# A change to a kernel

A Trainium2 kernel in raw Bass. Each change is traced through the code before it is run; then its result is given, and at the end why.

## The inputs

From the reference program:

~~~python
D_MODEL = 1024
BATCH = 1
SEQ = 2048
DEPTH = 1
DEC_BATCH = 8
DEC_SEQ = 8
PAST_LEN = 8192
PAGE_SIZE = 128
MIX_WIDTH = D_MODEL
ATT_WIDTH = MIX_WIDTH // 2
HEAD_DIM = 64
N_HEADS = ATT_WIDTH // HEAD_DIM
POOL_WIDTH = MIX_WIDTH - ATT_WIDTH
POOL_WINDOWS = (2, 4, 8, 16)
N_POOL_GROUPS = len(POOL_WINDOWS)
POOL_GROUP_DIM = POOL_WIDTH // N_POOL_GROUPS
MAX_WINDOW = max(POOL_WINDOWS)
IN_WIDTH = 3 * ATT_WIDTH + N_HEADS + POOL_WIDTH
D_FF = ((8 * D_MODEL // 3 + 127) // 128) * 128
CONV_WIDTH = 3
Q_BLOCK = 128
LN_EPS = 1e-5
ATTN_SCALE = HEAD_DIM ** -0.5
ALPHA = (2 * DEPTH) ** 0.25
BETA = (8 * DEPTH) ** -0.25
FORGET_BIAS_MIN = 3.0
FORGET_BIAS_MAX = 10.0
FORGET_W_SCALE = 0.1
NEG_INF = -1e30
kernel_name = "hymba_fox_pool_convffn_step"
~~~

The reference program's inputs, by name, type and shape:

~~~text
x_prompt: float32 [1, 2048, 1024]
x_sample: float32 [8, 8, 1024]
cache_k: float32 [1, 640, 128, 8, 64]
cache_v: float32 [1, 640, 128, 8, 64]
cache_logf: float32 [1, 640, 128, 8]
state_pool: float32 [1, 8, 15, 512]
state_conv: float32 [1, 8, 2, 5632]
page_table: int32 [8, 64]
w_in: float32 [1, 1024, 2056]
b_f: float32 [1, 8]
w_pool: float32 [1, 4, 128, 128]
pool_scale: float32 [1, 512]
w_out: float32 [1, 1024, 1024]
ln1_g: float32 [1, 1024]
ln1_b: float32 [1, 1024]
w_up: float32 [1, 1024, 5632]
b_up: float32 [1, 5632]
w_conv: float32 [1, 3, 5632]
b_conv: float32 [1, 5632]
w_down: float32 [1, 2816, 1024]
ln2_g: float32 [1, 1024]
ln2_b: float32 [1, 1024]
~~~

## The kernel

This version passes the check below. Parts that the changes do not touch are left out, as marked.

~~~python
from contextlib import ExitStack
import numpy as np
import concourse.bass as bass
from concourse import mybir
F32 = mybir.dt.float32
BF16 = mybir.dt.bfloat16
F32R = mybir.dt.float32r
I32 = mybir.dt.int32
ALU = mybir.AluOpType
ACT = mybir.ActivationFunctionType
AXX = mybir.AxisListType.X
P = 128
D = 1024
DC = D // P
SEQ = 2048
NB, NT = 8, 8
S = NB * NT
# ... lines 18 to 23 left out
IW = 3 * AW + H + PW
UO = 3 * AW + H
FF = 2816
FC = FF // P
PAGE = 128
NPG = 64
# ... lines 30 to 32 left out
ALPHA = 2.0 ** 0.25
EPS = 1e-5
NEG = -1e30
TB = 512
# ... lines 37 to 42 left out
    def sb(self, name, shape, dt=F32):
        return self.ctx.enter_context(self.nc.sbuf_tensor(f"{self.tag}_{name}", shape, dt))
    def ps(self, name, shape, dt=F32):
        return self.ctx.enter_context(self.nc.psum_tensor(f"{self.tag}_ps_{name}", shape, dt))
    def sem(self, name):
        self.sems.append(self.nc.alloc_semaphore(name=f"{self.tag}_{name}"))
        return self.sems[-1]
# ... lines 50 to 55 left out
        self.eng, self.sem, self.base, self.n = eng, sem, 0, 0
# ... lines 57 to 62 left out
def stage_project(nc, io, sc, persist):
    NG = 5
    GC = [412, 412, 412, 412, 408]
    GO = [sum(GC[:g]) for g in range(NG)]
    assert sum(GC) == IW
    NT1 = TILES + 1
    BANKS = 3
# ... lines 70 to 79 left out
    with ExitStack() as ctx:
        m = Mem(nc, ctx, "A")
        ident, fgate, uTs = persist["ident"], persist["fgate"], persist["uTs"]
        w_hi, w_lo = m.sb("w_hi", [P, DC, IW], F32R), m.sb("w_lo", [P, DC, IW], F32R)
        xin = m.sb("xin", [P, D])
# ... lines 85 to 90 left out
        ps_x = m.ps("x", [P, 2, 512])
# ... lines 92 to 94 left out
        raw_in = [m.sem(f"raw_in{c}") for c in range(DC)]
        w_hi_done, w_lo_done = m.sem("w_hi_done"), m.sem("w_lo_done")
        x_in, st_in = m.sem("x_in"), m.sem("st_in")
        x_turned, x_hi_done, x_lo_done = m.sem("x_turned"), m.sem("x_hi_done"), m.sem("x_lo_done")
# ... lines 99 to 106 left out
        def _(sp):
# ... lines 108 to 147 left out
            for b in range(NB):
                sp.dma_start(io["pool_sample"][b, MAXW - 1 - NT:MAXW - 1, :],
                             samp[b * NT:(b + 1) * NT, UO:IW]).then_inc(st_done, 16)
# ... lines 151 to 156 left out
        def _(pe):
            def x_transposes(t):
                pe.wait_ge(x_in, 16 * (t + 1))
                if t:
                    pe.wait_ge(x_lo_done, t)
# ... lines 162 to 164 left out
                last.then_inc(x_turned, 1)
            def project(t, g):
                k = NG * t + g
                if g == 0:
                    pe.wait_ge(x_lo_done, t + 1)
# ... lines 170 to 173 left out
                out, cols = ps_p[:, k % BANKS, 0:GC[g]], slice(GO[g], GO[g] + GC[g])
# ... lines 175 to 220 left out
        def _(act):
            def x_out(t):
                act.wait_ge(x_turned, t + 1)
                if t >= 2:
                    act.wait_ge(proj, NG * (t - 1))
                nc.scalar.copy(x_hi[:, t % 2, :, :].rearrange("p c t -> p (c t)"),
                               ps_x[:, :, :].rearrange("p a b -> p (a b)")).then_inc(x_hi_done, 1)
            def out(t, g):
# ... lines 229 to 232 left out
                nc.scalar.copy(prow[:, t % 2, GO[g]:GO[g] + GC[g]], ps_p[:, k % BANKS, 0:GC[g]]).then_inc(p_act, 1)
            def turned_out(t):
# ... lines 235 to 240 left out
                nc.scalar.copy(ut[:, :, :].rearrange("p c t -> p (c t)"), ps_t[:, 2, :]).then_inc(hi_out, 1)
            x_out(0)
            for c in range(DC):
                act.wait_ge(raw_in[c], 16)
                nc.scalar.copy(w_hi[:, c, :], prow[:, c % 2, :]).then_inc(w_hi_done, 1)
# ... lines 246 to 254 left out
        def _(dve):
            def x_rest(t):
                dve.wait_ge(x_hi_done, t + 1)
                nc.vector.tensor_tensor(x_lo[:, t % 2, :, :].rearrange("p c t -> p (c t)"),
                                        ps_x[:, :, :].rearrange("p a b -> p (a b)"),
                                        x_hi[:, t % 2, :, :].rearrange("p c t -> p (c t)").bitcast(F32),
                                        ALU.subtract).then_inc(x_lo_done, 1)
# ... lines 262 to 319 left out
def stage_gates_pool(nc, io, sc, persist):
    with ExitStack() as ctx:
# ... lines 322 to 328 left out
        before = m.sb("before", [P, P])
# ... lines 330 to 359 left out
        def _(sp):
# ... lines 361 to 372 left out
            sp.dma_start(io["logf_sample"], lfv[0:S, TILES, :]).then_inc(stored, 16)
# ... lines 374 to 378 left out
            for g in range(G):
# ... lines 380 to 382 left out
                sp.dma_start(sc["poolT"][TILES, :, g, 0:S], mixed[:, g % 2, SEQ:]).then_inc(mix_stored[g % 2], 16)
# ... lines 384 to 387 left out
        def _(dve):
# ... lines 389 to 405 left out
            nc.vector.tensor_scalar(css[:, :], ps_s[0:S, P:P + H], -1.0 / SCALE, None, ALU.mult).then_inc(cs_ready, 1)
# ... lines 407 to 415 left out
            for g in range(G):
# ... lines 417 to 420 left out
                src, srcs = uT[:, g, :], uTs[:, g, :, :]
                for k in range(g + 1):
                    sh = 1 << k
                    dst, dsts = (wa, sa) if k % 2 == 0 else (wb, sb_)
# ... lines 425 to 428 left out
                    src, srcs = dst[:, :], dsts[:, :, :]
# ... lines 430 to 465 left out
def stage_attention(nc, io, sc, persist):
# ... lines 467 to 514 left out
    with ExitStack() as ctx:
# ... lines 516 to 524 left out
        both = m.sb("both", [P, HD])
# ... lines 526 to 534 left out
        t_done, hi_done, t_free, pv_done = m.sem("t_done"), m.sem("hi_done"), m.sem("t_free"), m.sem("pv_done")
# ... lines 536 to 539 left out
        def _(sp):
            sp.dma_start(both[0:HD, :], io["c_ident"][0:HD, 0:HD]).then_inc(c_in, 16)
            sp.dma_start(both[HD:P, :], io["c_ident"][0:HD, 0:HD]).then_inc(c_in, 16)
            for h in range(H):
# ... lines 544 to 548 left out
                for dst, a in ((qs[0:HD, par, :], 0), (qs[HD:P, par, :], 1), (ks[0:HD, par, :], 2),
                               (ks[HD:P, par, :], 2), (q2[0:HD, par, :], 0), (k2[0:HD, par, :], 3)):
                    sp.dma_start(dst.bitcast(F32), sc["qk"][a, c, rows, :]).then_inc(head_in[par], 16)
# ... lines 552 to 557 left out
        def _(pe):
            def logits(n, r, j):
# ... lines 560 to 563 left out
                cols = slice(q * P, (q + 1) * P)
# ... lines 565 to 627 left out
        def _(dve):
# ... lines 629 to 644 left out
            def rest(i):
                o = skip(i) * P
                dve.wait_ge(hi_done, i + 1)
# ... lines 648 to 675 left out
        def _(act):
# ... lines 677 to 686 left out
            def high(i):
# ... lines 688 to 691 left out
                nc.scalar.copy(p_hi[:, i % PBUF, o:512], ps_t[:, tick_of[i] % 3, o:512]).then_inc(hi_done, 1)
            def o_out(n):
# ... lines 694 to 696 left out
                nc.scalar.copy(oT[:, n % 2, :], ps_o[:, :]).then_inc(o_copied, 1)
# ... lines 698 to 743 left out
def stage_mix_prompt(nc, io, sc, persist):
    with ExitStack() as ctx:
        m = Mem(nc, ctx, "Dp")
        ident, att = persist["ident"], persist["att"]
        raw = m.sb("raw", [P, 2, D])
        w_hi, w_lo = m.sb("w_hi", [P, DC, D], F32R), m.sb("w_lo", [P, DC, D], F32R)
        gain, shift = m.sb("gain", [P, D]), m.sb("shift", [P, D])
        norm = Norm(nc, m, gain, shift)
        xin = m.sb("xin", [P, 2, D])
# ... lines 753 to 757 left out
        ps_y = m.ps("y", [P, 2, 2, 512])
        ps_r = m.ps("r", [P, 2, 512])
        raw_in = [m.sem(f"raw_in{c}") for c in range(DC)]
        w_hi_done, w_lo_done, g_in = m.sem("w_hi_done"), m.sem("w_lo_done"), m.sem("g_in")
        x_in = [m.sem("x_in0"), m.sem("x_in1")]
# ... lines 763 to 770 left out
        def _(sp):
            def load(t):
# ... lines 773 to 778 left out
                sp.dma_start(xin[:, par, :], io["x_prompt"][0, t * P:(t + 1) * P, :]).then_inc(x_in[par], 16)
            for c in range(DC):
                if c >= 2:
                    sp.wait_ge(w_lo_done, c - 1)
                sp.dma_start(raw[:, c % 2, :], io["w_out"][0, c * P:(c + 1) * P, :]).then_inc(raw_in[c], 16)
# ... lines 784 to 791 left out
        def _(pe):
# ... lines 793 to 806 left out
            def products(t, h, c):
                out, cols = ps_y[:, t % 2, h, :], slice(h * 512, (h + 1) * 512)
# ... lines 809 to 837 left out
        def _(act):
            def split_w(c):
                act.wait_ge(raw_in[c], 16)
                nc.scalar.copy(w_hi[:, c, :], raw[:, c % 2, :]).then_inc(w_hi_done, 1)
            def att_high(t):
# ... lines 843 to 845 left out
                nc.scalar.copy(e_hi[:, t % 2, 0:AC, :].rearrange("p c t -> p (c t)"), ps_a[:, t % 2, :]).then_inc(a_hi, 1)
            def pool_high(t):
# ... lines 848 to 850 left out
                nc.scalar.copy(e_hi[:, t % 2, AC:DC, :], pin[:, t % 2, :, :]).then_inc(p_hi, 1)
# ... lines 852 to 878 left out
        def _(dve):
# ... lines 880 to 890 left out
            for t in range(TILES):
# ... lines 892 to 895 left out
                dve.wait_ge(x_in[par], 16 * (t // 2) + 16)
# ... lines 897 to 918 left out
def stage_prepare(nc, io, sc, persist):
    with ExitStack() as ctx:
# ... lines 921 to 955 left out
        def _(sp):
            for dst, name in ((sel[:, :, :], "c_seln"), (nmask[:, :], "c_nmask"), (rowmask[:, :], "c_rowmask"),
                              (later[:, :], "c_later"), (latep[:, :], "c_latep"), (ids[:, :], "page_rows")):
                sp.dma_start(dst, io[name]).then_inc(cin, 16)
# ... lines 960 to 1097 left out
def stage_ffn_decode(nc, io, sc, persist):
    N, TPB, ST, RAW, UN, PARTS = TB, TB // P, 2, 3, NPG // 4, NPG // 4 + 1
# ... lines 1100 to 1137 left out
    with ExitStack() as ctx:
# ... lines 1139 to 1144 left out
        raw = m.sb("raw", [P, RAW, D])
        w_hi, w_lo = m.sb("w_hi", [P, 4, 512], F32R), m.sb("w_lo", [P, 4, 512], F32R)
        coef = m.sb("coef", [P, FC, 2, 5])
        h = m.sb("h", [P, 2, 2 + N])
        cv = m.sb("cv", [P, 2, N])
        g = m.sb("g", [P, FC, N])
        g_hi, g_lo = m.sb("g_hi", [P, 3, ST * P], F32R), m.sb("g_lo", [P, 3, ST * P], F32R)
        hist = m.sb("hist", [P, FC, 2, 2])
        ps_u = m.ps("u", [P, 2, 512])
        ps_y = m.ps("y", [P, ST, 2, 512])
# ... lines 1155 to 1170 left out
        g_in, coef_in, x_in, r_in, cin = m.sem("g_in"), m.sem("coef_in"), m.sem("x_in"), m.sem("r_in"), m.sem("cin")
        raw_in = [m.sem(f"raw_in{i}") for i in range(RAW)]
        hi_done, lo_done, w_used = m.sem("hi_done"), m.sem("lo_done"), m.sem("w_used")
        x_hi_done, x_lo_done = m.sem("x_hi_done"), m.sem("x_lo_done")
        up_out, halos, tails, tap0, taps = m.sem("up_out"), m.sem("halos"), m.sem("tails"), m.sem("tap0"), m.sem("taps")
        gelu_done, prod_done, chain = m.sem("gelu_done"), m.sem("prod_done"), m.sem("chain")
        g_hi_done, g_lo_done = m.sem("g_hi_done"), m.sem("g_lo_done")
# ... lines 1178 to 1199 left out
        def _(sp):
            def load_w(unit):
                b, i = unit // UNITS, unit % UNITS
                if unit >= RAW:
                    sp.wait_ge(lo_done, 2 * (unit - RAW) + 2)
                src = io["w_up_t"][i // 2, :, i % 2, :, :].rearrange("p c k -> p (c k)") if i < 2 * FC else \
                    io["w_down"][0, (i - 2 * FC) % FC * P:((i - 2 * FC) % FC + 1) * P, :]
                sp.dma_start(raw[:, unit % RAW, :], src).then_inc(raw_in[unit % RAW], 16)
            def load_x(b):
                if b:
                    sp.wait_ge(w_used, HB * (b - 1) + UPH)
                for k in range(TPB):
                    sp.dma_start(x_lo[:, :, k * P:(k + 1) * P].bitcast(F32), sc["x1T"][TPB * b + k]).then_inc(x_in, 16)
# ... lines 1213 to 1217 left out
            def load_k(half):
# ... lines 1219 to 1221 left out
                if half >= KR:
                    sp.wait_ge(k_turned, half - KR + 1)
                for j in range(2):
                    sp.dma_start(kin[:, half % KR, j, :], io["cache_k"][ds(pages[j], 1), :, :].rearrange("a t c -> (a t) c"))\
                        .then_inc(k_in[half % KR], 16)
            def load_bias(pair):
# ... lines 1228 to 1230 left out
                cols = (s % 2) * NPG * 32 + u * P
                sp.dma_start(wT[:, pair % 2, :], sc["wT"][s // 2, :, cols:cols + 2 * P]).then_inc(wT_in[pair % 2], 16)
# ... lines 1233 to 1244 left out
            for dst, name in ((sel[:, :, :], "c_sel"), (lsel[:, :, :], "c_lsel"), (osel[:, :, :], "c_osel"), (ids[:, :], "page_ids")):
                sp.dma_start(dst, io[name]).then_inc(cin, 16)
# ... lines 1247 to 1256 left out
            for q in range(NQ):
                b, i, f, gv, hf = where(q)
# ... lines 1259 to 1285 left out
        def _(pe):
            def product(out, a_hi, a_lo, b_hi, b_lo, first, last):
                nc.tensor.matmul(out, a_hi, b_hi, start=first, stop=False)
                nc.tensor.matmul(out, a_hi, b_lo, start=False, stop=False)
                return nc.tensor.matmul(out, a_lo, b_hi, start=False, stop=last)
            def up_half(q, b, f, gv, hf):
                e = 2 * (FC * b + f) + gv
                if f == 0 and gv == 0 and hf == 0:
                    pe.wait_ge(x_lo_done, DC // 2 * (b + 1))
                pe.wait_ge(lo_done, q + 1)
                if hf == 0 and e >= 2:
                    pe.wait_ge(up_out, e - 1)
                for k in range(DC // 2):
                    c, cols = DC // 2 * hf + k, slice(k * P, (k + 1) * P)
# ... lines 1300 to 1302 left out
            def down_half(q, b, k, hf):
                f, G, dk = k % FC, sweep_of(q), SWEEPS * FC * b + k
                pe.wait_ge(lo_done, q + 1)
                if hf == 0:
                    pe.wait_ge(g_lo_done, dk + 1)
# ... lines 1308 to 1392 left out
            for q in range(NQ):
                b, i, f, gv, hf = where(q)
# ... lines 1395 to 1411 left out
        def _(act):
            def high(q):
                unit = q // 2
                if q % 2 == 0:
                    act.wait_ge(raw_in[unit % RAW], 16 * (unit // RAW + 1))
                if q >= 4:
                    act.wait_ge(w_used, q - 3)
                nc.scalar.copy(w_hi[:, q % 4, :], raw[:, unit % RAW, q % 2 * 512:(q % 2 + 1) * 512]).then_inc(hi_done, 1)
            def round_x(b, c):
                if c == 0:
                    act.wait_ge(x_in, 16 * TPB * (b + 1))
                nc.scalar.copy(x_hi[:, c:c + 2, :], x_lo[:, c:c + 2, :].bitcast(F32)).then_inc(x_hi_done, 1)
            def round_g(dk):
# ... lines 1425 to 1430 left out
                nc.scalar.copy(g_hi[:, dk % 3, :], g[:, f, w * ST * P:(w + 1) * ST * P]).then_inc(g_hi_done, 1)
            def up_done(q, b, f, gv):
                nf = FC * b + f
                e = 2 * nf + gv
                if gv == 0:
                    act.wait_ge(taps, 2 * nf)
                    act.wait_ge(tails, nf)
                    nc.scalar.copy(h[:, :, 0:2], hist[:, f, :, :]).then_inc(halos, 1)
                act.wait_ge(w_used, q + 1)
                nc.scalar.activation(h[:, gv, 2:2 + N], ps_u[:, gv, :], ACT.Identity, bias=coef[:, f, gv, 0:1]).then_inc(up_out, 1)
# ... lines 1441 to 1443 left out
                nc.scalar.activation(cv[:, gv, :], h[:, gv, 0:N], ACT.Identity, bias=coef[:, f, gv, 4:5],
                                     scale=coef[:, f, gv, 1:2]).then_inc(tap0, 1)
                if gv == 1:
                    nc.scalar.copy(hist[:, f, :, :], h[:, :, N:N + 2]).then_inc(tails, 1)
                    act.wait_ge(taps, 2 * nf + 1)
                    nc.scalar.activation(cv[:, 0, :], cv[:, 0, :], ACT.Gelu_apprx_tanh).then_inc(gelu_done, 1)
            def copy_logits(s, u):
# ... lines 1451 to 1455 left out
                nc.scalar.copy(logits[:, :, u * P:(u + 1) * P], ps_s.rearrange("p (s k) -> p s k", s=2)).then_inc(s_copied, 1)
# ... lines 1457 to 1480 left out
            for q in range(NQ):
                b, i, f, gv, hf = where(q)
# ... lines 1483 to 1509 left out
        def _(dve):
            links, norm_links = Link(dve, chain), Link(dve, norm.chain)
            def low(q):
                dve.wait_ge(hi_done, q + 1)
                nc.vector.tensor_tensor(w_lo[:, q % 4, :], raw[:, q // 2 % RAW, q % 2 * 512:(q % 2 + 1) * 512],
                                        w_hi[:, q % 4, :].bitcast(F32), ALU.subtract).then_inc(lo_done, 1)
            def rest_of_x(b, c):
                dve.wait_ge(x_hi_done, DC // 2 * b + c // 2 + 1)
                rest = x_lo[:, c:c + 2, :]
                nc.vector.tensor_tensor(rest, rest.bitcast(F32), x_hi[:, c:c + 2, :].bitcast(F32), ALU.subtract)\
                    .then_inc(x_lo_done, 1)
            def rest_of_g(dk):
# ... lines 1522 to 1524 left out
                nc.vector.tensor_tensor(g_lo[:, dk % 3, :], g[:, f, w * ST * P:(w + 1) * ST * P],
                                        g_hi[:, dk % 3, :].bitcast(F32), ALU.subtract).then_inc(g_lo_done, 1)
            def conv(b, f, gv):
                e = 2 * (FC * b + f) + gv
                dve.wait_ge(tap0, e + 1)
                links(nc.vector.scalar_tensor_tensor(cv[:, gv, :], h[:, gv, 1:1 + N], coef[:, f, gv, 2:3], cv[:, gv, :],
                                                     ALU.mult, ALU.add))
                nc.vector.scalar_tensor_tensor(cv[:, gv, :], h[:, gv, 2:2 + N], coef[:, f, gv, 3:4], cv[:, gv, :],
                                               ALU.mult, ALU.add).then_inc(taps, 1)
            def gate(b, f):
                nf = FC * b + f
                dve.wait_ge(gelu_done, nf + 1)
                dve.wait_ge(taps, 2 * nf + 2)
                if b:
                    dve.wait_ge(g_lo_done, SWEEPS * FC * b)
                nc.vector.tensor_tensor(g[:, f, :], cv[:, 0, :], cv[:, 1, :], ALU.mult).then_inc(prod_done, 1)
            def residual(q):
                G = sweep_of(q)
                dve.wait_ge(r_in, 16 * ST * (G + 1))
                for hf in range(2):
                    dve.wait_ge(w_used, q + hf)
                    for i in range(ST):
                        cols = r[:, i, hf * 512:(hf + 1) * 512]
                        nc.vector.scalar_tensor_tensor(cols, cols, ALPHA, ps_y[:, i, hf, :], ALU.mult, ALU.add).then_inc(y_read, 1)
# ... lines 1549 to 1554 left out
            def turn_k(n):
                for half in (2 * n, 2 * n + 1):
                    dve.wait_ge(k_in[half % KR], 32 * (half // KR + 1))
                    if n:
                        dve.wait_ge(s_done, n)
                    nc.vector.transpose(kt[:, :, half % 2 * 64:(half % 2 + 1) * 64].rearrange("p f (j t) -> p j f t", j=2),
                                        kin[:, half % KR, :, :].rearrange("p j (f t) -> p j f t", t=32)).then_inc(k_turned, 1)
# ... lines 1562 to 1586 left out
            def between(s, x):
                if x == 1:
# ... lines 1589 to 1598 left out
                    if s < NB:
# ... lines 1600 to 1604 left out
                        nc.vector.tensor_copy(mxe[0:2, :].rearrange("s (h b q) -> s h b q", h=4, b=4),
                                              mxb[:, :].rearrange("s (h q) -> s h q", h=4).unsqueeze(2)
                                              .to_broadcast([2, 4, 4, NT])).then_inc(mxe_ready, 1)
                if x == 2:
                    if s < NB:
                        dve.wait_ge(mxe_pe, s + 1)
                    if s:
                        dve.wait_ge(turned_pe, s)
                        for hh in range(2):
                            half = slice(64 * hh, 64 * hh + 64)
                            last = nc.vector.tensor_copy(attT_s[half, :, NT * (s - 1):NT * s],
                                                         ps_t[half, 2 * P + 16:2 * P + 80].rearrange("p (c e) -> p c e", c=AC)
                                                         [:, :, NT * hh:NT * hh + NT])
# ... lines 1618 to 1636 left out
            for q in range(NQ):
                b, i, f, gv, hf = where(q)
# ... lines 1639 to 1642 left out
                if is_up(q) and hf == 0 and (f or gv):
                    conv(b, f if gv else f - 1, 1 - gv)
                    if gv == 0:
                        gate(b, f - 1)
                if not is_up(q):
# ... lines 1648 to 1654 left out
                    if sweep_end(q):
                        residual(q)
# ... lines 1657 to 1661 left out
                if q in step_at:
                    kind, s, u = step_at[q]
                    if kind == "T":
# ... lines 1665 to 1683 left out
        def _(pool):
# ... lines 1685 to 1703 left out
            for q in range(NQ):
                for k in range(ST):
                    if lag(q, 2 + k):
                        finish(sweep_of(q - 2 - k), k)
                if q in step_at:
                    kind, s, u = step_at[q]
                    if kind == "T" and UN * s + u and UN * s + u + 1 < NK:
                        load_v(UN * s + u + 1)
# ... lines 1712 to 1722 stand in the diff
        gain1, shift1 = m.sb("gain1", [P, D]), m.sb("shift1", [P, D])
# ... lines 1724 to 1738 stand in the diff
        var, root, inv, t1 = (m.sb(n, [P, 1]) for n in ("var", "root", "inv", "t1"))
        ps_y = m.ps("y", [P, 2, 512])
        ps_x = m.ps("x", [P, 512])
        ps_h = m.ps("h", [P, 2, 512])
        ps_b = m.ps("b", [P, 2, 512])
        raw_in = [m.sem(f"raw_in{i}") for i in range(RAW)]
        x_in, p_in, g1_in, g2_in, c_in, s_in = (m.sem(n) for n in ("x_in", "p_in", "g1_in", "g2_in", "c_in", "s_in"))
# ... lines 1746 to 1752 stand in the diff
        g_hi_done, g_lo_done, tails = m.sem("g_hi_done"), m.sem("g_lo_done"), m.sem("tails")
        chain, stored = m.sem("chain"), m.sem("stored")
        block = ctx.enter_context(nc.Block())
# ... lines 1756 to 1763 stand in the diff
                    src = src.rearrange("(c p) d -> p c d", p=P)
                elif n < FIRST_DOWN:
                    src = io["w_up_t"][n - FIRST_UP].rearrange("p g c k -> p (g c k)")
                else:
                    k = n - FIRST_DOWN
                    src, dst = io["w_down"][0, k * 2 * P:(k + 1) * 2 * P, :], dst.rearrange("p (c d) -> p c d", c=2)
                    src = src.rearrange("(c p) d -> p c d", p=P)
                sp.dma_start(dst, src).then_inc(raw_in[n % RAW], 16)
# ... lines 1772 to 1778 stand in the diff
            sp.dma_start(hist[:, :, :, :, :], io["state_conv_t"]).then_inc(s_in, 16)
            for n in range(FIRST_UP, NU):
                load_w(n)
            sp.dma_start(gain2[:, :], io["ln2_g"].partition_broadcast(P).rearrange("p a d -> p (a d)")).then_inc(g2_in, 16)
            sp.dma_start(shift2[:, :], io["ln2_b"].partition_broadcast(P).rearrange("p a d -> p (a d)")).then_inc(g2_in, 16)
# ... lines 1784 to 1786 left out
            sp.dma_start(io["y_sample"], r[0:N, :]).then_inc(stored, 16)
            sp.wait_ge(stored, 32)
        @block.tensor
        def _(pe):
            def product(out, a_hi, a_lo, b_hi, b_lo, first, last):
# ... lines 1792 to 1806 stand in the diff
            def turn_back(j):
                pe.wait_ge(h_copied, j + 1)
                if j >= 2:
                    pe.wait_ge(up_out, j - 1)
                for q in range(4):
# ... lines 1812 to 1815 left out
            for n in range(FIRST_UP):
                pe.wait_ge(lo_done, n + 1)
                for k in range(2):
                    c = 2 * n + k
                    for half in range(2):
                        cols = slice(k * D + half * 512, k * D + (half + 1) * 512)
                        last = product(ps_y[0:N, half, :], e_hi[:, c, :], e_lo[:, c, :], w_hi[:, n % RING, cols],
                                       w_lo[:, n % RING, cols], c == 0, c == DC - 1)
                last.then_inc(used, 1)
            pe.wait_ge(gained, 1)
            for c in range(DC):
                last = nc.tensor.transpose(ps_x[:, c * N:(c + 1) * N], r[0:N, c * P:(c + 1) * P], ident[0:N, 0:N])
            last.then_inc(x_turned, 1)
            pe.wait_ge(x_lo_done, 1)
            for j in range(PAIRS):
                up(j)
                if j:
                    turn_back(j - 1)
# ... lines 1834 to 1855 stand in the diff
            def copy_rows(j):
                act.wait_ge(used, FIRST_UP + 2 * j + 2)
                if j >= 2:
                    act.wait_ge(turned, j - 1)
                nc.scalar.copy(hrow[0:N, j % 2, :], ps_h[0:N, j % 2, :]).then_inc(h_copied, 1)
            def add_bias(j):
                act.wait_ge(turned, j + 1)
                for i in range(2):
                    for gv in range(2):
                        q, f = 2 * i + gv, 2 * j + i
                        last = nc.scalar.activation(h[:, f, gv, :, 2:2 + T],
                                                    ps_b[:, j % 2, q * N:(q + 1) * N].rearrange("p (s t) -> p s t", s=NB),
                                                    ACT.Identity, bias=coef[:, f, gv, 0:1])
# ... lines 1869 to 1886 stand in the diff
            nc.scalar.copy(e_hi[:, 0:AC, :], attT_s[:, :, :]).then_inc(e_hi_done, 1)
            act.wait_ge(p_in, 16)
            nc.scalar.copy(e_hi[:, AC:DC, :], pin[:, :, :]).then_inc(e_hi_done, 1)
            for n in range(FIRST_UP):
                high(n)
            act.wait_ge(s_in, 16)
            nc.scalar.copy(h[:, :, :, :, 0:2], hist[:, :, :, :, :]).then_inc(halos, 1)
            for n in range(FIRST_UP, FIRST_UP + 2):
                high(n)
            take_root(0)
# ... lines 1897 to 1910 stand in the diff
                    first_tap(j - 1)
                if 2 <= j <= PAIRS + 1:
                    gelu(j - 2)
                if j >= 3:
                    high_of_g(j - 3)
# ... lines 1916 to 1930 stand in the diff
                nc.vector.tensor_tensor(e_lo[:, part, :], src, e_hi[:, part, :].bitcast(F32), ALU.subtract).then_inc(e_lo_done, 1)
            def norm_row(k, gain, shift, g_in):
                row = r[0:N, :]
                for half in range(2):
                    last = nc.vector.bn_stats(stats[0:N, half, :], row[:, half * 512:(half + 1) * 512])
# ... lines 1936 to 1940 left out
                link(nc.vector.reciprocal(inv[0:N, :], root[0:N, :]))
                link(nc.vector.tensor_tensor(t1[0:N, :], inv[0:N, :], inv[0:N, :], ALU.mult))
                link(nc.vector.tensor_tensor(t1[0:N, :], t1[0:N, :], var[0:N, :], ALU.mult))
                link(nc.vector.tensor_scalar(t1[0:N, :], t1[0:N, :], -0.5, 1.5, ALU.mult, ALU.add))
                link(nc.vector.tensor_tensor(inv[0:N, :], inv[0:N, :], t1[0:N, :], ALU.mult))
# ... lines 1946 to 1956 stand in the diff
            def conv(j):
                dve.wait_ge(tap0, j + 1)
                for tap in range(1, 3):
                    for i in range(2):
# ... lines 1961 to 1967 stand in the diff
                        link(last)
                last.then_inc(conv_done, 1)
# ... lines 1970 to 1976 stand in the diff
                dve.wait_ge(gated, j + 1)
                nc.vector.tensor_tensor(g_lo[:, 2 * j:2 * j + 2, :], g[:, 2 * j:2 * j + 2, :],
                                        g_hi[:, 2 * j:2 * j + 2, :].bitcast(F32), ALU.subtract).then_inc(g_lo_done, 1)
            rest_of_e(0, slice(0, AC), attT_s[:, :, :])
            rest_of_e(1, slice(AC, DC), pin[:, :, :])
# ... lines 1982 to 2000 stand in the diff
                if 2 <= j <= PAIRS + 1:
# ... lines 2002 to 2010 stand in the diff
    c = {}
    f = np.float32
    c["c_ident"] = np.eye(P, dtype=f)
    c["c_upto"] = (r[:, None] <= r[None, :]).astype(f)
    c["c_before"] = ((r[:, None] % H == r[None, :] % H) & (r[:, None] // H < r[None, :] // H)).astype(f)
    q = np.arange(S)
    c["c_uptos"] = ((q[:, None] // NT == q[None, :] // NT) & (q[:, None] <= q[None, :])).astype(f)
    t = np.arange(MAXW)
    wins = 2 ** (np.arange(G) + 1)
    c["c_cnt"] = np.broadcast_to(wins[:, None] / np.minimum(t[None, :] + 1, wins[:, None]), (P, G, MAXW)).astype(f).copy()
# ... lines 2021 to 2038 left out
def lay_out_ffn(a):
    f32 = np.ascontiguousarray
    cols = np.stack([a["b_up"][0]] + [a["w_conv"][0, j] for j in range(3)] + [a["b_conv"][0]])
    return {"w_up_t": f32(a["w_up"][0].reshape(DC, P, 2, FC, P).transpose(3, 1, 2, 0, 4)),
            "coef_t": f32(cols.reshape(5, 2, FC, P).transpose(2, 3, 1, 0)),
            "state_conv_t": f32(a["state_conv"][0].reshape(NB, 2, 2, FC, P).transpose(4, 3, 2, 0, 1))}
def build(nc, io, sc):
    with ExitStack() as outer:
        m = Mem(nc, outer, "all")
        persist = {"ident": m.sb("ident", [P, P]), "identb": m.sb("identb", [P, P], BF16),
                   "causal": m.sb("causal", [P, P], BF16), "attT_s": m.sb("attT_s", [P, AC, S]),
# ... lines 2050 to 2056 left out
        with ExitStack() as ctx:
            pm = Mem(nc, ctx, "AB")
            persist["fgate"] = pm.sb("fgate", [P, TILES + 1, H])
            persist["uTs"] = pm.sb("uTs", [P, G, NB, MAXW - 1 + NT])
# ... lines 2061 to 2069 left out
OUTPUTS = {"y_prompt": (SEQ, D), "y_sample": (S, D), "k_prompt": (SEQ, AW), "v_prompt": (SEQ, AW),
           "logf_prompt": (SEQ, H), "pool_prompt": (MAXW - 1, PW), "conv_prompt": (P, FC, 2, 2),
           "k_sample": (S, AW), "v_sample": (S, AW), "logf_sample": (S, H),
           "pool_sample": (NB, MAXW - 1, PW), "conv_sample": (P, FC, 2, NB, 2)}
SCRATCH = {"qk": (4, AC, P, SEQ), "v": (H, P, TILES, P), "uT": (G, P, SEQ), "q_s": (S, AW), "aug": (H, 4, SEQ), "negc_s": (S, H),
           "poolT": (TILES + 1, P, G, P), "x1": (SEQ, D), "x1T": (TILES, P, DC, P),
           "qbd": (NB, P, 16 * 32), "wT": (NB // 2, P, P * 32), "vgrp": (NB, 32, AW)}
def kernel(**inputs):
# ... lines 2078 to 2080 left out
    arrays = {name: a[name] for name in ("x_prompt", "x_sample", "state_pool", "w_in", "b_f", "w_pool", "w_out",
                                         "ln1_g", "ln1_b", "w_down", "ln2_g", "ln2_b")}
    arrays["pool_scale_t"] = a["pool_scale"][0].reshape(G, P).T
# ... lines 2084 to 2087 left out
    arrays["page_rows"] = a["page_table"].reshape(NB // 2, P).T
# ... lines 2089 to 2092 left out
    io = {name: nc.dram_tensor(name, x.shape, mybir.dt.from_np(x.dtype), kind="ExternalInput").ap()
          for name, x in arrays.items()}
# ... lines 2095 to 2099 left out
    return (r["y_prompt"].reshape(1, SEQ, D), r["y_sample"].reshape(NB, NT, D),
# ... lines 2101 to 2103 left out
            r["k_sample"].reshape(1, NB, NT, *heads), r["v_sample"].reshape(1, NB, NT, *heads),
            r["logf_sample"].reshape(1, NB, NT, H), r["pool_sample"].reshape(1, NB, MAXW - 1, PW),
            r["conv_sample"].transpose(3, 4, 2, 1, 0).reshape(1, NB, 2, 2 * FF))
~~~

## The check

Each version is built for the chip and then run in the instruction-level simulator with its race detector on. The run must end, and the outputs must be finite and agree with the reference within bounds. A version can fail by a data race, a semaphore race, a deadlock, NaN or inf, wrong values, a read of memory that it has not written, or a refusal by the build. The simulator fills memory that was never written with NaN and refuses most reads of bytes that still belong to an earlier tile.

## Change 1, to the kernel above

~~~diff
--- before.py
+++ after.py
@@ -1712,11 +1712,17 @@
             for k in range(ST):
                 finish(SWEEPS * BLOCKS - 1, k)
 def stage_sample(nc, io, sc, persist):
-    N, T, RAW, RING, UNIT = S, NT, 4, 6, 2048
+    N, T, RAW, RING, LEAD, CV, UNIT = S, NT, 8, 4, 6, 4, 2048
     PAIRS = FC // 2
     OUTS, UPS, DOWNS = DC // 2, FC, FC // 2
     FIRST_UP, FIRST_DOWN = OUTS, OUTS + UPS
     NU = OUTS + UPS + DOWNS
+    def plain(n):
+        if n < FIRST_UP:
+            return False
+        return (n - FIRST_UP) // 2 % 3 == 1 if n < FIRST_DOWN else (n - FIRST_DOWN) % 3 == 2
+    split_units = [n for n in range(NU) if not plain(n)]
+    order_of = {n: k for k, n in enumerate(split_units)}
     with ExitStack() as ctx:
         m = Mem(nc, ctx, "S")
         ident, attT_s = persist["ident"], persist["attT_s"]
@@ -1724,15 +1730,16 @@
         gain2, shift2 = m.sb("gain2", [P, D]), m.sb("shift2", [P, D])
         raw = m.sb("raw", [P, RAW, UNIT])
         w_hi, w_lo = m.sb("w_hi", [P, RING, UNIT], F32R), m.sb("w_lo", [P, RING, UNIT], F32R)
-        xin, r = m.sb("xin", [P, D]), m.sb("r", [P, D])
+        r = m.sb("r", [P, D])
         pin = m.sb("pin", [P, G, N])
         e_hi, e_lo = m.sb("e_hi", [P, DC, N], F32R), m.sb("e_lo", [P, DC, N], F32R)
         x_hi, x_lo = m.sb("x_hi", [P, DC, N], F32R), m.sb("x_lo", [P, DC, N], F32R)
+        x_all = m.sb("x_all", [P, DC, N])
         hrow = m.sb("hrow", [P, 2, 512])
         coef = m.sb("coef", [P, FC, 2, 5])
         hist = m.sb("hist", [P, FC, 2, NB, 2])
         h = m.sb("h", [P, FC, 2, NB, 2 + T])
-        cv = m.sb("cv", [P, 2, 2, 2, N])
+        cv = m.sb("cv", [P, CV, 2, 2, N])
         g = m.sb("g", [P, FC, N])
         g_hi, g_lo = m.sb("g_hi", [P, FC, N], F32R), m.sb("g_lo", [P, FC, N], F32R)
         stats, mv = m.sb("stats", [P, 2, 6]), m.sb("mv", [P, 2])
@@ -1746,7 +1753,7 @@
         hi_done, lo_done, used = m.sem("hi_done"), m.sem("lo_done"), m.sem("used")
         e_hi_done, e_lo_done = m.sem("e_hi_done"), m.sem("e_lo_done")
         y_read, var_ready, root_ready, gained = m.sem("y_read"), m.sem("var_ready"), m.sem("root_ready"), m.sem("gained")
-        x_turned, x_hi_done, x_lo_done = m.sem("x_turned"), m.sem("x_hi_done"), m.sem("x_lo_done")
+        x_turned, x_hi_done, x_lo_done, x_kept = m.sem("x_turned"), m.sem("x_hi_done"), m.sem("x_lo_done"), m.sem("x_kept")
         h_copied, turned, halos, up_out = m.sem("h_copied"), m.sem("turned"), m.sem("halos"), m.sem("up_out")
         tap0 = m.sem("tap0")
         conv_done, gelu_done, gated = m.sem("conv_done"), m.sem("gelu_done"), m.sem("gated")
@@ -1756,8 +1763,10 @@
         @block.sync
         def _(sp):
             def load_w(n):
-                if n >= RAW:
-                    sp.wait_ge(lo_done, n - RAW + 1)
+                if n >= RAW and plain(n - RAW):
+                    sp.wait_ge(used, n - RAW + 1)
+                elif n >= RAW:
+                    sp.wait_ge(lo_done, order_of[n - RAW] + 1)
                 dst = raw[:, n % RAW, :]
                 if n < FIRST_UP:
                     src, dst = io["w_out"][0, n * 2 * P:(n + 1) * 2 * P, :], dst.rearrange("p (c d) -> p c d", c=2)
@@ -1772,7 +1781,7 @@
             sp.dma_start(pin[:, :, :], sc["poolT"][TILES, :, :, 0:N]).then_inc(p_in, 16)
             for n in range(FIRST_UP):
                 load_w(n)
-            sp.dma_start(xin[0:N, :], io["x_sample"].rearrange("b t d -> (b t) d")).then_inc(x_in, 16)
+            sp.dma_start(r[0:N, :], io["x_sample"].rearrange("b t d -> (b t) d")).then_inc(x_in, 16)
             sp.dma_start(gain1[:, :], io["ln1_g"].partition_broadcast(P).rearrange("p a d -> p (a d)")).then_inc(g1_in, 16)
             sp.dma_start(shift1[:, :], io["ln1_b"].partition_broadcast(P).rearrange("p a d -> p (a d)")).then_inc(g1_in, 16)
             sp.dma_start(coef[:, :, :, :], io["coef_t"].rearrange("f p g k -> p f g k")).then_inc(c_in, 16)
@@ -1792,15 +1801,27 @@
                 nc.tensor.matmul(out, a_hi, b_hi, start=first, stop=False)
                 nc.tensor.matmul(out, a_hi, b_lo, start=False, stop=False)
                 return nc.tensor.matmul(out, a_lo, b_hi, start=False, stop=last)
+            def arrived(n):
+                pe.wait_ge(raw_in[n % RAW], 16 * (n // RAW + 1))
             def up(j):
                 n = FIRST_UP + 2 * j
-                pe.wait_ge(lo_done, n + 2)
                 if j >= 2:
                     pe.wait_ge(h_copied, j - 1)
-                a = n % RING
+                out = ps_h[0:N, j % 2, :].rearrange("p (q k) -> p q k", q=4)
+                if plain(n):
+                    arrived(n)
+                    arrived(n + 1)
+                    pe.wait_ge(x_kept, 1)
+                    a = n % RAW
+                    w = raw[:, a:a + 2, :].rearrange("p a (g c k) -> p c (a g) k", g=2, c=DC)
+                    for c in range(DC):
+                        last = nc.tensor.matmul(out, x_all[:, c, :], w[:, c, :, :], start=c == 0, stop=c == DC - 1)
+                    last.then_inc(used, 2)
+                    return
+                pe.wait_ge(lo_done, order_of[n] + 2)
+                a = order_of[n] % RING
                 hi = w_hi[:, a:a + 2, :].rearrange("p a (g c k) -> p c (a g) k", g=2, c=DC)
                 lo = w_lo[:, a:a + 2, :].rearrange("p a (g c k) -> p c (a g) k", g=2, c=DC)
-                out = ps_h[0:N, j % 2, :].rearrange("p (q k) -> p q k", q=4)
                 for c in range(DC):
                     last = product(out, x_hi[:, c, :], x_lo[:, c, :], hi[:, c, :, :], lo[:, c, :, :], c == 0, c == DC - 1)
                 last.then_inc(used, 2)
@@ -1834,22 +1855,34 @@
             turn_back(PAIRS - 1)
             for k in range(DOWNS):
                 n = FIRST_DOWN + k
-                pe.wait_ge(lo_done, n + 1)
-                pe.wait_ge(g_lo_done, k + 1)
+                if plain(n):
+                    arrived(n)
+                    pe.wait_ge(gated, k + 1)
+                else:
+                    a = order_of[n] % RING
+                    pe.wait_ge(lo_done, order_of[n] + 1)
+                    pe.wait_ge(g_lo_done, k + 1)
                 for i in range(2):
                     f = 2 * k + i
                     for half in range(2):
                         cols = slice(i * D + half * 512, i * D + (half + 1) * 512)
-                        last = product(ps_y[0:N, half, :], g_hi[:, f, :], g_lo[:, f, :], w_hi[:, n % RING, cols],
-                                       w_lo[:, n % RING, cols], f == 0, f == FC - 1)
+                        if plain(n):
+                            last = nc.tensor.matmul(ps_y[0:N, half, :], g[:, f, :], raw[:, n % RAW, cols], start=f == 0,
+                                                    stop=f == FC - 1)
+                        else:
+                            last = product(ps_y[0:N, half, :], g_hi[:, f, :], g_lo[:, f, :], w_hi[:, a, cols],
+                                           w_lo[:, a, cols], f == 0, f == FC - 1)
                 last.then_inc(used, 1)
         @block.scalar
         def _(act):
             def high(n):
+                if plain(n):
+                    return
+                k = order_of[n]
                 act.wait_ge(raw_in[n % RAW], 16 * (n // RAW + 1))
-                if n >= RING:
-                    act.wait_ge(used, n - RING + 1)
-                nc.scalar.copy(w_hi[:, n % RING, :], raw[:, n % RAW, :]).then_inc(hi_done, 1)
+                if k >= RING:
+                    act.wait_ge(used, split_units[k - RING] + 1)
+                nc.scalar.copy(w_hi[:, k % RING, :], raw[:, n % RAW, :]).then_inc(hi_done, 1)
             def take_root(k):
                 act.wait_ge(var_ready, k + 1)
                 nc.scalar.activation(root[0:N, :], var[0:N, :], ACT.Sqrt).then_inc(root_ready, 1)
@@ -1869,18 +1902,18 @@
                 last.then_inc(up_out, 1)
             def first_tap(j):
                 act.wait_ge(up_out, j + 1)
-                if j >= 2:
-                    act.wait_ge(gated, j - 1)
+                if j >= CV:
+                    act.wait_ge(gated, j - CV + 1)
                 for i in range(2):
                     for gv in range(2):
                         f = 2 * j + i
-                        last = nc.scalar.activation(cv[:, j % 2, i, gv, :].rearrange("p (s t) -> p s t", s=NB),
+                        last = nc.scalar.activation(cv[:, j % CV, i, gv, :].rearrange("p (s t) -> p s t", s=NB),
                                                     h[:, f, gv, :, 0:T], ACT.Identity, bias=coef[:, f, gv, 4:5],
                                                     scale=coef[:, f, gv, 1:2])
                 last.then_inc(tap0, 1)
             def gelu(j):
                 act.wait_ge(conv_done, j + 1)
-                nc.scalar.activation(cv[:, j % 2, :, 0, :], cv[:, j % 2, :, 0, :], ACT.Gelu_apprx_tanh).then_inc(gelu_done, 1)
+                nc.scalar.activation(cv[:, j % CV, :, 0, :], cv[:, j % CV, :, 0, :], ACT.Gelu_apprx_tanh).then_inc(gelu_done, 1)
             def high_of_g(j):
                 act.wait_ge(gated, j + 1)
                 nc.scalar.copy(g_hi[:, 2 * j:2 * j + 2, :], g[:, 2 * j:2 * j + 2, :]).then_inc(g_hi_done, 1)
@@ -1897,14 +1930,15 @@
             high(FIRST_UP + 2)
             act.wait_ge(x_turned, 1)
             nc.scalar.copy(x_hi[:, :, :].rearrange("p c t -> p (c t)"), ps_x[:, :]).then_inc(x_hi_done, 1)
-            for n in range(FIRST_UP + 3, FIRST_UP + RING):
+            nc.scalar.copy(x_all[:, :, :].rearrange("p c t -> p (c t)"), ps_x[:, :]).then_inc(x_kept, 1)
+            for n in range(FIRST_UP + 3, FIRST_UP + LEAD):
                 high(n)
             act.wait_ge(c_in, 16)
             for j in range(PAIRS + 3):
                 if j < PAIRS:
                     copy_rows(j)
-                for n in range(FIRST_UP + RING + 2 * j, FIRST_UP + RING + 2 * j + 2):
-                    if n < FIRST_DOWN + RING:
+                for n in range(FIRST_UP + LEAD + 2 * j, FIRST_UP + LEAD + 2 * j + 2):
+                    if n < FIRST_DOWN + LEAD:
                         high(n)
                 if 1 <= j <= PAIRS:
                     add_bias(j - 1)
@@ -1916,15 +1950,18 @@
             act.wait_ge(up_out, PAIRS)
             act.wait_ge(halos, 1)
             nc.scalar.copy(hist[:, :, :, :, :], h[:, :, :, :, T:T + 2]).then_inc(tails, 1)
-            for n in range(FIRST_DOWN + RING, NU):
+            for n in range(FIRST_DOWN + LEAD, NU):
                 high(n)
             take_root(1)
         @block.vector
         def _(dve):
             link = Link(dve, chain)
             def rest(n):
-                dve.wait_ge(hi_done, n + 1)
-                nc.vector.tensor_tensor(w_lo[:, n % RING, :], raw[:, n % RAW, :], w_hi[:, n % RING, :].bitcast(F32),
+                if plain(n):
+                    return
+                k = order_of[n]
+                dve.wait_ge(hi_done, k + 1)
+                nc.vector.tensor_tensor(w_lo[:, k % RING, :], raw[:, n % RAW, :], w_hi[:, k % RING, :].bitcast(F32),
                                         ALU.subtract).then_inc(lo_done, 1)
             def rest_of_e(k, part, src):
                 dve.wait_ge(e_hi_done, k + 1)
@@ -1946,11 +1983,11 @@
                 dve.wait_ge(g_in, 32)
                 link(nc.vector.scalar_tensor_tensor(row, row, mv[0:N, 0:1], gain[0:N, :], ALU.subtract, ALU.mult))
                 nc.vector.scalar_tensor_tensor(row, row, inv[0:N, :], shift[0:N, :], ALU.mult, ALU.add).then_inc(gained, 1)
-            def residual(src, units, k):
+            def residual(units, k):
                 dve.wait_ge(used, units)
                 for half in range(2):
                     cols = slice(half * 512, (half + 1) * 512)
-                    last = nc.vector.scalar_tensor_tensor(r[0:N, cols], src[0:N, cols], ALPHA, ps_y[0:N, half, :],
+                    last = nc.vector.scalar_tensor_tensor(r[0:N, cols], r[0:N, cols], ALPHA, ps_y[0:N, half, :],
                                                           ALU.mult, ALU.add)
                 last.then_inc(y_read, 1)
                 dve.wait_ge(y_read, k + 1)
@@ -1961,7 +1998,7 @@
                         for gv in range(2):
                             f = 2 * j + i
                             src = h[:, f, gv, :, tap:tap + T]
-                            dst = cv[:, j % 2, i, gv, :].rearrange("p (s t) -> p s t", s=NB)
+                            dst = cv[:, j % CV, i, gv, :].rearrange("p (s t) -> p s t", s=NB)
                             w = coef[:, f, gv, 1 + tap:2 + tap]
                             last = nc.vector.scalar_tensor_tensor(dst, src, w, dst, ALU.mult, ALU.add)
                     if tap < 2:
@@ -1970,7 +2007,7 @@
             def gate(j):
                 dve.wait_ge(gelu_done, j + 1)
                 dve.wait_ge(conv_done, j + 1)
-                nc.vector.tensor_tensor(g[:, 2 * j:2 * j + 2, :], cv[:, j % 2, :, 0, :], cv[:, j % 2, :, 1, :], ALU.mult)\
+                nc.vector.tensor_tensor(g[:, 2 * j:2 * j + 2, :], cv[:, j % CV, :, 0, :], cv[:, j % CV, :, 1, :], ALU.mult)\
                     .then_inc(gated, 1)
             def rest_of_g(j):
                 dve.wait_ge(g_hi_done, j + 1)
@@ -1982,19 +2019,19 @@
             for n in range(FIRST_UP + 1):
                 rest(n)
             dve.wait_ge(x_in, 16)
-            residual(xin, FIRST_UP, 0)
+            residual(FIRST_UP, 0)
             norm_row(0, gain1, shift1, g1_in)
             rest(FIRST_UP + 1)
             dve.wait_ge(x_hi_done, 1)
             nc.vector.tensor_tensor(x_lo[:, :, :].rearrange("p c t -> p (c t)"), ps_x[:, :],
                                     x_hi[:, :, :].rearrange("p c t -> p (c t)").bitcast(F32), ALU.subtract).then_inc(x_lo_done, 1)
-            for n in range(FIRST_UP + 2, FIRST_UP + RING):
+            for n in range(FIRST_UP + 2, FIRST_UP + LEAD):
                 rest(n)
             dve.wait_ge(c_in, 16)
             dve.wait_ge(halos, 1)
             for j in range(PAIRS + 4):
-                for n in range(FIRST_UP + RING + 2 * j, FIRST_UP + RING + 2 * j + 2):
-                    if n < FIRST_DOWN + RING:
+                for n in range(FIRST_UP + LEAD + 2 * j, FIRST_UP + LEAD + 2 * j + 2):
+                    if n < FIRST_DOWN + LEAD:
                         rest(n)
                 if 4 <= j:
                     rest_of_g(j - 4)
@@ -2002,9 +2039,9 @@
                     conv(j - 2)
                 if 3 <= j <= PAIRS + 2:
                     gate(j - 3)
-            for n in range(FIRST_DOWN + RING, NU):
+            for n in range(FIRST_DOWN + LEAD, NU):
                 rest(n)
-            residual(r, NU, 1)
+            residual(NU, 1)
             norm_row(1, gain2, shift2, g2_in)
 def constants():
     r = np.arange(P)
~~~

### Trace

1. The diff, hunk by hunk.
- Constants: `RAW` 4→8, `RING` 6→4, new `LEAD` 6 and `CV` 4; `plain`, `split_units`, `order_of`.
- Buffers: `xin` dropped, `x_all` [P, 8, 64] added, `cv` 2→4 slots.
- Semaphores: `x_kept` added; `raw_in` has 8 entries.
- `load_w`: waits on `used` or `lo_done`.
- x_sample now lands in `r`.
- `up` and the down loop: plain F32 matmuls from `raw`, with `x_all` or `g`.
- `high`/`rest`: skip plain units and index by `order_of`.
- `first_tap`, `gelu`, `conv`, `gate`: modulo `CV`.
- ACT: second copy out of `ps_x`; `LEAD` replaces `RING` in loop bounds.
- `residual`: in place on `r`.

2. Numbers. FC = 22, so FIRST_UP = 4, FIRST_DOWN = 26, NU = 37, PAIRS = 11. Plain units are 6,7, 12,13, 18,19, 24,25 (pairs 1, 4, 7, 10) and 28, 31, 34. The 26 split units have orders 0..5 → n 0..5; 6..9 → 8..11; 10..13 → 14..17; 14..17 → 20..23; 18,19 → 26,27; 20,21 → 29,30; 22,23 → 32,33; 24,25 → 35,36.

3. Space. `raw` grows from 32768 to 65536 bytes per partition; `w_hi` plus `w_lo` shrink from 98304 to 65536. `xin` returns 4096, `x_all` takes 2048, and `cv` goes from 2048 to 4096. The net is zero. PSUM is unchanged.

4. Slices across slot ends. Split pairs use `a = order_of[n] % RING`: orders 4, 6, 8, 10, 12, 14, 16 give 0, 2, 0, 2, 0, 2, 0. Plain pairs use `n % RAW`: 6, 4, 2, 0. Every `a:a + 2` stays inside its buffer.
The view `"p a (g c k) -> p c (a g) k"` merges a step of 2048 with a step of 1024 at count 2, which is regular. `w[:, c, :, :]` is [128, 4, 128], matching `out` at [64, 4, 128], 512 fp32 in one bank.

5. Operands. `x_all`, `g` and `raw` are F32 in SBUF, and both sides of each plain matmul are F32. The Trainium skill's tensor engine page allows a moving operand of 128×512 for all dtypes. In the down group F32R and F32 matmuls add into the same fp32 `ps_y`. `f == 0` lies in unit 26 (split), and `f == 21` in unit 36, (36-26)%3 = 1, also split, so start and stop come from `product`. Plain units in between pass False for both. The group is closed properly.

6. Raw slots: can a load overwrite a live slot?
- `load_w(8)` waits `lo_done` ≥ 1, which follows both the ACT and the DVE read of unit 0.
- `load_w(14)` replaces plain 6 and waits `used` ≥ 7. `used` goes 6→8 at up(1), whose last matmul carries the increment.
- `load_w(26)` waits `used` ≥ 19, reached when pair 7 sets 20.
- `load_w(36)` replaces 28 and waits `used` ≥ 29, which is the count after down k = 2 (4+22+3).

Each `raw_in` entry has one load in flight, since the next load to a slot follows a consumer that already waited for the previous one. The skill's DMA page asks for exactly one semaphore per in-flight slot.

7. Split ring: `act.wait_ge(used, split_units[k - RING] + 1)`.
- n=4: `used` ≥ 1; n=5: ≥ 2.
- n=8, k=6: ≥ 3; n=9: ≥ 4. These are in the lead loop, after the out units finished.
- n=10, k=8, at ACT j=0: ≥ 5, and copy_rows(0) has already waited for 6.
- n=14, k=10, at j=2: ≥ 9, after copy_rows(2) waited for 10.
- n=26, k=18, at j=8: ≥ 21, after `used` ≥ 22.
- n=29, k=20, at j=9: ≥ 23, after 24.
- n=30 at j=10: ≥ 24.

The loop limit is n < 32, so 30 and 31 are its last, and the tail starts at FIRST_DOWN + LEAD = 32. No unit is skipped or repeated. DVE writes `w_lo` only after `hi_done` ≥ k+1, hence after the same slot release.

8. Is there a cycle? up(0) needs `lo_done` ≥ 6: DVE does rest(5) before the x_lo subtract. up(2) needs 8: rest(8) and rest(9) precede the DVE loop. up(3) needs 10: rest(10), rest(11) are in DVE j=0, after ACT j=0. up(5) needs 12: highs at ACT j=2, whose loads 14 and 15 need only up(1). Loads 20 and 21 need up(4) and are read at ACT j=5, after copy_rows(5). Each wait points backwards.
In the tail, high(32) wants `used` ≥ 27, down 0, which needs units 26 and 27 (already split) and `g_lo_done`. Unit 36 wants load 36, after down 2, and `used` ≥ 31, down 4. Down 2, 5 and 8 need only arrivals and `gated`. `used` ends at 4+22+11 = 37, as `residual(NU, 1)` expects.

9. `cv` slots. `first_tap(j)` overwrites slot j%4, last read by gate(j-4). It waits `gated` ≥ j-3, that gate's increment. At j=4 it waits for 1. ACT j=5 issues first_tap(4), while gate(0) is in DVE iteration 3. Closed.

10. `r` and `g`. `r[0:N, :]` is filled by the DMA that raises `x_in`, and `dve.wait_ge(x_in, 16)` stands before `residual(FIRST_UP, 0)`. The halves touch disjoint columns, each in place at equal addresses. PE reads `r` only after `gained`, and the second residual comes after `used` = 37. `g[:, 2k:2k+2]` is written by gate(k), which raises `gated` to k+1, the plain down wait; nothing rewrites `g`.

11. `x_all`. ACT writes it after `x_turned`, and PE reads it only after `pe.wait_ge(x_kept, 1)` in up(1). Later plain pairs follow on the same queue. Another issue: the second `nc.scalar.copy(x_all..., ps_x)` comes right after the copy that raises `x_hi_done`, and DVE's subtract reads `ps_x` after `dve.wait_ge(x_hi_done, 1)` alone. Nothing orders these two reads. They use one bank and the same partitions, and the skill's PSUM page says that even read against read collides on silicon.
As bytes, there is no conflict: neither access changes `ps_x`, and the outputs are `x_all` and `x_lo`. No PE write to `ps_x` follows. So values cannot depend on the order; only a checker that models simultaneous bank reads would object.

12. Arithmetic. Plain units use unsplit fp32 operands, against three-term splits elsewhere, so precision should not fall. Split and plain units cover each of the 22 feature chunks once.

13. Weighing. Ring, raw-slot, deadlock and first-write questions all close on printed waits, and space does not move. The riskiest new access is the second ACT read of `ps_x` beside DVE's read. It is a real hazard on the chip if they overlap, but a race over data needs a writer, and the only writer is ordered by `act.wait_ge(x_turned, 1)`. The forecast is a pass, with the remaining doubt on that bank conflict (B).

Verdict before the run: it passes the check (chance of passing: 73 in 100).

### Result

The version failed with a data race.

~~~text
PsumBankConflict: PSUM bank conflict (core 0): DVE READ(S_ps_x) and the earlier Activation READ(S_ps_x) both use PSUM bank 2, partitions 0-31, and nothing orders them: the earlier instruction is Activation instruction #2749 and engine DVE is only synchronized with Activation instructions through #2748.
Prior Instruction I-52568 : ACT TensorCopy out=[dt.float32@S_x_all_set:[[512, 128], [1, 512]]] in=[dt.float32@S_ps_x_set:[[512, 128], [1, 512]]]  update:S[S_x_kept]++1
Current Instruction I-52873 : DVE TensorTensor wait:S[S_x_hi_done]>=1 out=[dt.float32r@S_x_lo_set:[[512, 128], [1, 512]]] in=[dt.float32@S_ps_x_set:[[512, 128], [1, 512]], dt.float32@S_x_hi_set:[[512, 128], [1, 512]]] op=AluOpType.subtract  update:S[S_x_lo_done]++1
~~~

## Trying a fix

Step 11 already found this pair: Activation #2749 is the copy into `x_all` that raises `x_kept`, and DVE's subtract is synchronized only through #2748 by `x_hi_done`. Both read `S_ps_x` in bank 2. DVE must also wait for `x_kept`, since only the second copy raises it.

~~~diff
--- before.py
+++ after.py
@@ -2024,4 +2024,5 @@
             rest(FIRST_UP + 1)
             dve.wait_ge(x_hi_done, 1)
+            dve.wait_ge(x_kept, 1)
             nc.vector.tensor_tensor(x_lo[:, :, :].rearrange("p c t -> p (c t)"), ps_x[:, :],
                                     x_hi[:, :, :].rearrange("p c t -> p (c t)").bitcast(F32), ALU.subtract).then_inc(x_lo_done, 1)
~~~

The added wait puts both ACT reads of `ps_x` before DVE's read. The second copy needs only `x_turned` and ACT's own order, so no cycle appears, and `x_kept` still ends at 1 for both waiters. Space and counts stay as they were. The doubt left is a later fault hidden by this stop, such as in the plain matmuls or the raw slots, whose printed waits all close on a recount. Chance of passing: 90 in 100.

The patched version passed the check.

The pass confirms the added wait: both ACT reads of `ps_x` now precede DVE's, and the later doubts about the plain matmuls and raw slots did not show. The patch cures the fault, though the patched version was not run on a chip. It gives up only an overlap of the second copy with the subtract, which the bank rule forbids anyway. ACT's copy into `x_all` stays, and the printed lines show no other place to mend.

## Why change 1 failed

The rule that decides the case is in the Trainium skill's PSUM page: two engines may not access one bank and quadrant at once, reads against reads included. No writer is needed.

A chip can be harmed: the page measured `PSUM_COLLISION` for ScalarE-read with VectorE-read on trn2. It needs the two reads to overlap in time.

Before the change there was only one ACT read of `ps_x`, and its own increment released DVE's.

The trace in hindsight. Step 11 found the exact pair and cited the right page, then dismissed it: "So values cannot depend on the order". That contradicts the page, which says colliding readers mostly get wrong data. Step 13 repeated the error with "a race over data needs a writer", and left open whether the checker models simultaneous bank reads. Taking the page's rule as one that the race detector enforces would have turned the forecast into a failure.

Step 3's "The net is zero" is right: +32768 −32768 −4096 +2048 +2048. Step 12's "precision should not fall" was asserted without a source, though the patched version's outputs stayed within bounds. Step 8's "needs units 26 and 27" for down 0 is false but harmless: down 0 reads only unit 26 and waits `order_of[26] + 1` = 19 on `lo_done`. The patched version's pass bears out the ring, raw-slot and deadlock conclusions of steps 6 to 8 as far as the check reaches.

To carry over. When a change adds a second PSUM read on one engine after the increment that releases another engine's read of the same bank, check that a wait covers the new read too. Two reads from different engines need ordering per bank and quadrant even when nothing writes.
